# A change to a kernel

A Trainium2 kernel in Tile for eight cores. Each change is traced through the code before it is run; then its result is given, and at the end why.

## The inputs

From the reference program:

~~~python
D_MODEL = 1024
BATCH = 1
SEQ = 512
DEPTH = 2
GRID_W = 64
CTX_LEN = 256
N_MIXERS = 2
N_HEADS = 8
KV_HEADS = 2
GROUP = N_HEADS // KV_HEADS
HEAD_DIM = D_MODEL // N_HEADS
Q_DIM = N_HEADS * HEAD_DIM
KV_DIM = KV_HEADS * HEAD_DIM
AXIS_DIM = HEAD_DIM // 2
AXIS_PAIRS = AXIS_DIM // 2
ROPE_THETA = 10000.0
Q_BLOCK = 128
ATTN_SCALE = 1.0 / math.sqrt(HEAD_DIM)
POOL_WINDOWS = (2, 4, 8, 16)
POOL_GROUPS = len(POOL_WINDOWS)
POOL_CH = D_MODEL // POOL_GROUPS
D_FF = 2816
CONV_W = 3
N_MOD = 6
EPS = 1e-6
kernel_name = "hybrid_attn_pool_convffn_diffusion_trunk"
_drawn_inputs = setup_float32
def setup_float32(seed: int = 0) -> dict:
    key = jax.random.key(0)
    ks = jax.random.split(key, 32)
    f32 = jnp.float32
    n_attn = (DEPTH + N_MIXERS - 1) // N_MIXERS
    n_pool = DEPTH // N_MIXERS
    nrm = lambda k, shape, s: jax.random.normal(k, shape, f32) * s
    gain = lambda k, shape: 1.0 + 0.05 * jax.random.normal(k, shape, f32)
    return {
        "x": nrm(ks[0], (BATCH, SEQ, D_MODEL), 1.0),
        "c": nrm(ks[1], (BATCH, D_MODEL), 1.0),
        "ctx": nrm(ks[2], (BATCH, CTX_LEN, D_MODEL), 1.0),
        "c_ctx": nrm(ks[3], (D_MODEL,), 1.0),
        "w_mod": nrm(ks[4], (DEPTH, D_MODEL, N_MOD * D_MODEL), 0.5 * D_MODEL ** -0.5),
        "b_mod": nrm(ks[5], (DEPTH, N_MOD * D_MODEL), 0.02),
        "g_pre_mix": gain(ks[6], (DEPTH, D_MODEL)),
        "g_post_mix": gain(ks[7], (DEPTH, D_MODEL)),
        "g_pre_ffn": gain(ks[8], (DEPTH, D_MODEL)),
        "g_post_ffn": gain(ks[9], (DEPTH, D_MODEL)),
        "w_qkv": nrm(ks[10], (n_attn, D_MODEL, Q_DIM + 2 * KV_DIM), D_MODEL ** -0.5),
        "g_q": gain(ks[11], (n_attn, HEAD_DIM)),
        "g_k": gain(ks[12], (n_attn, HEAD_DIM)),
        "w_o": nrm(ks[13], (n_attn, Q_DIM, D_MODEL), Q_DIM ** -0.5),
        "w_pool": nrm(ks[14], (n_pool, POOL_GROUPS, POOL_CH, POOL_CH), POOL_CH ** -0.5),
        "b_pool": nrm(ks[15], (n_pool, POOL_GROUPS, POOL_CH), 0.02),
        "pool_scale": gain(ks[16], (n_pool, D_MODEL)),
        "w_up": nrm(ks[17], (DEPTH, D_MODEL, 2 * D_FF), D_MODEL ** -0.5),
        "conv_w": nrm(ks[18], (DEPTH, CONV_W, D_FF), CONV_W ** -0.5),
        "conv_b": nrm(ks[19], (DEPTH, D_FF), 0.02),
        "w_down": nrm(ks[20], (DEPTH, D_FF, D_MODEL), D_FF ** -0.5),
    }
def setup_float32(seed=0):
    import zlib
    import numpy as np
    out = dict(_drawn_inputs(seed))
    spreads = {}
    factors = {'g_pre_mix': 3.556,
     'g_post_mix': 2.795,
     'g_post_ffn': 2.804,
     'g_q': 8.0,
     'g_k': 8.0,
     'b_pool': 8.0,
     'pool_scale': 4.211,
     'conv_b': 8.0}
    for name, (base, spread) in spreads.items():
        noise = np.random.default_rng([zlib.crc32(name.encode()), seed]).standard_normal(out[name].shape)
        drawn = base * np.exp(spread * noise) if base else spread * noise
        out[name] = __import__('jax').numpy.asarray(drawn.astype(out[name].dtype))
    for name, factor in factors.items():
        out[name] = (out[name] * factor).astype(out[name].dtype)
    return out
def setup_inputs():
    return {k: jnp.asarray(v).astype(jnp.bfloat16) for k, v in setup_float32(0).items()}
~~~

## The kernel

This version passes the check below.

~~~python
import math
import ml_dtypes
import numpy as np
import concourse.bass as bass
from concourse import mybir
A = mybir.ActivationFunctionType
O = mybir.AluOpType
X = mybir.AxisListType
BF = mybir.dt.bfloat16
F16 = mybir.dt.float16
F32 = mybir.dt.float32
ALL = ("core_a", "core_b", "hbm")
RG = [list(range(8))]
EPS = 1e-6
SCALE = 1.0 / math.sqrt(128.0)
INFLIGHT = 4
WARM_A, WARM_B, WARM_C = 6, 5, 3
FFM = [(0, 128), (128, 128), (256, 96)]
def input_shard_spec():
    return {
        "x": (None, ALL, None),
        "ctx": (None, ALL, None),
        "c": (None, ALL),
        "c_ctx": (ALL,),
        "w_mod": (None, ALL, None),
        "conv_w": (None, None, ALL),
        "conv_b": (None, ALL),
    }
def _tables():
    inv = 10000.0 ** (-np.arange(32, dtype=np.float64) / 32)
    t = np.arange(512)
    ang = np.stack([(t // 64)[:, None] * inv, (t % 64)[:, None] * inv], axis=1)
    cos, sin = np.cos(ang), np.sin(ang)
    C = np.stack([cos, cos], axis=2).reshape(512, 128)
    S = np.stack([-sin, sin], axis=2).reshape(512, 128)
    rope = np.zeros((8, 128, 2, 96), np.float32)
    rope[:, :, 0, 64:] = 1.0
    for r in range(8):
        rope[r, :, 0, :64] = C[r * 64:(r + 1) * 64].T
        rope[r, :, 1, :64] = S[r * 64:(r + 1) * 64].T
    own = np.zeros((8, 128, 2, 4, 64), np.float32)
    halo = np.zeros((8, 128, 4, 64), np.float32)
    for r in range(8):
        for g, w in enumerate((2, 4, 8, 16)):
            for u in range(64):
                tt = r * 64 + u
                lo, hi = max(0, tt - w // 2), min(512, tt + w - w // 2)
                for s in range(lo, hi):
                    v = 1.0 / (hi - lo) - (1.0 if s == tt else 0.0)
                    rs, us = s // 64, s % 64
                    if rs == r:
                        own[r, us, 0, g, u] = v
                        own[r, 64 + us, 1, g, u] = v
                    elif us < 8:
                        halo[r, rs * 8 + us, g, u] = v
                    else:
                        halo[r, 64 + rs * 8 + us - 56, g, u] = v
    band = np.concatenate([own.reshape(8, 128, 512), halo.reshape(8, 128, 256)], axis=2)
    return rope, band.astype(np.float16)
def _consts16():
    ident = np.eye(128)
    perm = np.zeros((128, 128))
    for d in range(128):
        perm[d ^ 32, d] = 1.0
    p = np.arange(128)
    comb = (p[:, None] % 64 == p[None, :] % 64) / 1024.0
    combc = (p[:, None] % 32 == p[None, :] % 32) / 1024.0
    return np.concatenate([ident, perm, comb, combc], axis=1).astype(np.float16)
def kernel(tc, ins, outs):
    nc = tc.nc
    out = outs[0]
    V, S, G, T, SP = nc.vector, nc.scalar, nc.gpsimd, nc.tensor, nc.sync
    rope_np, band_np = _tables()
    rope_d = nc.inline_tensor(rope_np, name="rope_tab")
    band_d = nc.inline_tensor(band_np, name="band_tab")
    c16_d = nc.inline_tensor(_consts16(), name="c16_tab")
    pid = SP.partition_id()
    SYNC = mybir.DependencyInfo(mybir.DependencyClass.Sync, mybir.DependencyReason.DATA)
    with (
        tc.sbuf_pool(name="sb", bufs=1) as sb,
        tc.sbuf_pool(name="wk", bufs=1) as wk,
        tc.psum_pool(name="pp", bufs=1) as pp,
        tc.manual_schedule(),
    ):
        def bank(name):
            return pp.tile([128, 512], F32, name=name, tag="b", bufs=8)
        recent = []
        gates = []
        def gate(i):
            gates.append(i)
        def wload(dst, src):
            i = SP.dma_start(out=dst, in_=src)
            if len(recent) >= INFLIGHT:
                tc.add_manual_dep(i.ins, recent[-INFLIGHT].ins.name, SYNC, reason="bounded prefetch")
            while gates:
                tc.add_manual_dep(i.ins, gates.pop().ins.name, SYNC, reason="after the exchange")
            recent.append(i)
        cc = sb.tile([128, 2], BF, name="cc")
        S.dma_start(out=cc[:, 0:1], in_=ins["c"].rearrange("o p -> p o"))
        S.preload_act_table_set("natural_log_exp_and_others")
        eps = sb.tile([128, 1], F32, name="eps")
        V.memset(eps[:], EPS)
        zero = sb.tile([128, 1], F32, name="zero")
        V.memset(zero[:], 0.0)
        onesb = sb.tile([128, 128], BF, name="onesb")
        V.memset(onesb[:], 1.0)
        mean = sb.tile([128, 128], BF, name="mean")
        V.memset(mean[:], 1.0 / 128)
        warm = sb.tile([128, 512], BF, name="warm")
        V.memset(warm[:], 0.0)
        def warmup(n, b=None):
            b = bank("pw") if b is None else b
            for _ in range(n):
                T.matmul(b[:], warm[:, 0:128], warm[:], start=True, stop=True)
        xf = sb.tile([128, 512], BF, name="xf")
        cf = sb.tile([64, 512], BF, name="cf")
        wm0 = sb.tile([128, 6144], BF, name="wm0", tag="wm")
        c16 = sb.tile([128, 4, 128], F16, name="c16")
        SP.dma_start(out=cc[:, 1:2], in_=ins["c_ctx"][:].unsqueeze(1))
        wload(wm0[:, 0:1024], ins["w_mod"][0, :, 0:1024])
        wload(wm0[:, 1024:2048], ins["w_mod"][0, :, 1024:2048])
        S.dma_start(out=xf[0:64, :], in_=ins["x"][0, :, 0:512])
        SP.dma_start(out=xf[64:128, :], in_=ins["x"][0, :, 512:1024])
        S.dma_start(out=c16[:], in_=c16_d[:, :].rearrange("p (k f) -> p k f", k=4))
        SP.dma_start(out=cf[0:32, :], in_=ins["ctx"][0, :, 0:512])
        S.dma_start(out=cf[32:64, :], in_=ins["ctx"][0, :, 512:1024])
        pa = sb.tile([114, 128], BF, name="pa")
        pb = sb.tile([56, 128], BF, name="pb")
        cv = sb.tile([8, 352], BF, name="cv")
        brow = sb.tile([1, 1024], BF, name="brow")
        G.dma_start(out=pa[0:96, :], in_=ins["b_mod"].rearrange("l (k p) -> (l k) p", p=128))
        G.dma_start(out=pa[96:112, :], in_=ins["g_pre_mix"].rearrange("l (k p) -> (l k) p", p=128))
        G.dma_start(out=pa[112:113, :], in_=ins["g_q"][:, :])
        G.dma_start(out=pa[113:114, :], in_=ins["g_k"][:, :])
        wkv = sb.tile([128, 8, 512], BF, name="wkv", tag="wkv")
        wq = [sb.tile([128, 8, 512], BF, name=f"wq{hq}", tag=f"wdn10{hq}") for hq in range(2)]
        wq_r = ins["w_qkv"][0].rearrange("(j p) n -> p j n", p=128)
        def load_qkv():
            for q in range(1, 4):
                wload(wkv[:, 2 * q:2 * q + 2, :], wq_r[:, 2 * q:2 * q + 2, 1024:1536])
            SP.dma_start(out=rope[:], in_=rope_d[bass.ds(pid, 1)].rearrange("o p c t -> (o p) c t"))
            for hq in range(2):
                for q in range(4):
                    wload(wq[hq][:, 2 * q:2 * q + 2, :], wq_r[:, 2 * q:2 * q + 2, hq * 512:(hq + 1) * 512])
        def load_mod0():
            for q in range(4):
                wload(wm0[:, 2048 + q * 1024:3072 + q * 1024], ins["w_mod"][0, :, 2048 + q * 1024:3072 + q * 1024])
        wload(wkv[:, 0:2, :], wq_r[:, 0:2, 1024:1536])
        rope = sb.tile([128, 2, 96], F32, name="rope")
        band = sb.tile([128, 768], F16, name="band")
        wo = sb.tile([128, 8, 1024], BF, name="wo", tag="bigB")
        wup = [None] * 2
        wdn = [[None] * 3 for l in range(2)]
        wm1 = sb.tile([128, 6144], BF, name="wm1", tag="wm")
        wpl = sb.tile([128, 4, 2, 256], BF, name="wpl")
        def load_wo():
            wo_r = ins["w_o"][0].rearrange("(j p) n -> p j n", p=128)
            for q in range(8):
                wload(wo[:, q, :], wo_r[:, q, :])
        def load_pool():
            for g in range(0, 4, 2):
                wload(wpl[:, g:g + 2], ins["w_pool"][0, g:g + 2].rearrange("g (k p) e -> p g k e", p=128))
            SP.dma_start(out=band[:], in_=band_d[bass.ds(pid, 1)].rearrange("o p f -> (o p) f"))
        def load_mod1(qs):
            for q in qs:
                wload(wm1[:, q * 1024:(q + 1) * 1024], ins["w_mod"][1, :, q * 1024:(q + 1) * 1024])
        def load_up(l, qs=range(2)):
            wup[l] = wup[l] or sb.tile([128, 8, 2, 352], BF, name=f"wup{l}", tag="wup")
            r = ins["w_up"][l].rearrange("(j p) n -> p j n", p=128)
            for q in qs:
                for hv in range(2):
                    wload(wup[l][:, 4 * q:4 * q + 4, hv, :], r[:, 4 * q:4 * q + 4, bass.ds(pid * 352 + hv * 2816, 352)])
        def load_dn(l, m, qs=range(8)):
            r = ins["w_down"][l].rearrange("(r k) n -> k r n", k=352)
            o, n = FFM[m]
            tag = f"wdn{l}{m}" if l == 0 else ("bigA", "bigB", "wdn00")[m]
            if wdn[l][m]:
                t = None
            elif tag == "bigA":
                t = [sb.tile([128, 4, 1024], BF, name=f"wdn{l}{m}{i}", tag=f"wdn10{i}") for i in range(2)]
            else:
                w = sb.tile([128, 8, 1024], BF, name=f"wdn{l}{m}", tag=tag)
                t = [w[:, 0:4, :], w[:, 4:8, :]]
            wdn[l][m] = wdn[l][m] or t
            t = wdn[l][m]
            for q in qs:
                wload(t[q // 4][0:n, q % 4, :], r[o:o + n, q, :])
        ident, perm = c16[:, 0, :], c16[:, 1, :]
        cmb = sb.tile([128, 2, 128], F32, name="cmb")
        comb, combc = cmb[:, 0, :], cmb[:, 1, :]
        def rstd(dst, ms, bias=eps):
            n = dst.shape[0]
            S.activation(dst, ms, A.Ln, bias=bias[0:n, :])
            S.activation(dst, dst, A.Exp, scale=-0.5, bias=zero[0:n, :])
        def rstd_sqrt(dst, ms, bias=eps):
            S.activation(dst, ms, A.Sqrt, bias=bias[0:dst.shape[0], :])
            V.reciprocal(dst, dst)
        nothing = lambda *a: None
        def gather(dst, src, pattern):
            with tc.collective(replica_groups=RG, shared_outs=[dst], sems=1) as col:
                (recv,) = col.sems
                inc = col.remote_dma_broadcast_einops(dst, src, remote_sem=recv, repeat=pattern)
                col.wait_inc(recv, inc, acquire=[dst])
        pw = bank("pw")
        warmup(8, pw)
        sc = sb.tile([128, 2], F16, name="sc")
        e1 = sb.tile([128, 2], F32, name="e1")
        S.activation(e1[:], cc[:], A.Exp, scale=-1.0)
        V.tensor_scalar(e1[:], e1[:], 1.0, None, O.add)
        V.reciprocal(e1[:], e1[:])
        V.tensor_tensor(sc[:], e1[:], cc[:], O.mult)
        pm = bank("pm")
        for kj in range(16):
            T.matmul(pm[:, kj * 2:kj * 2 + 2], wm0[:, kj * 128:(kj + 1) * 128], sc[:], start=True, stop=True)
        mp = sb.tile([128, 32], F32, name="mp")
        gate(V.tensor_copy(mp[:], pm[:, 0:32]))
        load_qkv()
        ma = sb.tile([128, 8, 32], F32, name="ma")
        gather(ma[:], mp[:], "R p f -> S p R f")
        for i, n in enumerate(("g_post_mix", "g_pre_ffn", "g_post_ffn")):
            G.dma_start(out=pb[i * 16:(i + 1) * 16, :], in_=ins[n].rearrange("l (k p) -> (l k) p", p=128))
        G.dma_start(out=pb[48:56, :], in_=ins["pool_scale"].rearrange("l (k p) -> (l k) p", p=128))
        G.dma_start(out=cv[0:6, :], in_=ins["conv_w"].rearrange("l j f -> (l j) f"))
        G.dma_start(out=cv[6:8, :], in_=ins["conv_b"][:, :])
        G.dma_start(out=brow[:], in_=ins["b_pool"].rearrange("l g e -> l (g e)"))
        junkA = wk.tile([128, 512], BF, name="junkA")
        junkV = wk.tile([128, 512], BF, name="junkV")
        V.tensor_copy(cmb[:], c16[:, 2:4, :])
        r0 = sb.tile([128, 1], F32, name="r0")
        rc = sb.tile([64, 1], F32, name="rc")
        s2 = sb.tile([128, 1], F32, name="s2")
        sy = sb.tile([128, 1], F32, name="sy")
        ssc = sb.tile([64, 1], F32, name="ssc")
        ptp = bank("ptp")
        T.matmul(ptp[:, 0:114], pa[:], ident[0:114, 0:114], start=True, stop=True)
        S.activation(junkA[:], xf[:], A.Square, accum_out=sy[:])
        S.activation(junkA[0:64, :], cf[:], A.Square, accum_out=ssc[:])
        pst, pstc = bank("pst"), bank("pstc")
        T.matmul(pst[:, 0:1], comb, sy[:], start=True, stop=True)
        T.matmul(pstc[0:64, 0:1], combc[0:64, 0:64], ssc[:], start=True, stop=True)
        pcol = sb.tile([128, 114], F32, name="pcol")
        V.tensor_copy(pcol[:], ptp[:, 0:114])
        rstd(r0[:], pst[:, 0:1])
        bmod = pcol[:, 0:96].rearrange("p (l k j) -> p l k j", l=2, k=6)
        gpre = pcol[:, 96:112].rearrange("p (l j) -> p l j", l=2)
        m1 = sb.tile([128, 2, 8, 2], F32, name="m1")
        V.tensor_reduce(m1[:].rearrange("p k j v -> p (k j v)"), ma[:].rearrange("p r f -> p f r"), X.X, O.add)
        V.tensor_tensor(m1[:], m1[:], bmod[:, 0, 0:2, :].unsqueeze(3).to_broadcast([128, 2, 8, 2]), O.add)
        Gm = sb.tile([128, 2, 8], F32, name="Gm")
        V.scalar_tensor_tensor(Gm[:].rearrange("p v j -> p j v"), m1[:, 1, :, :], 1.0,
                               gpre[:, 0, :].unsqueeze(2).to_broadcast([128, 8, 2]), O.add, O.mult)
        def diag_of(r, n, name):
            d = wk.tile([128, 128], F16, name=name, tag=name)
            V.tensor_scalar(d[0:n, 0:n], ident[0:n, 0:n], r, None, O.mult)
            return d
        def transposed(b, src, n, d):
            for i in range(4):
                T.matmul(b[:, i * n:(i + 1) * n], src[0:n, i * 128:(i + 1) * 128], d[0:n, 0:n], start=True, stop=True)
        dx = diag_of(r0[:], 128, "dx")
        rstd(rc[:], pstc[0:64, 0:1])
        dc = diag_of(rc[:], 64, "dc")
        bx, bc = bank("bx"), bank("bc")
        transposed(bx, xf, 128, dx)
        transposed(bc, cf, 64, dc)
        warmup(WARM_A, pw)
        hT = sb.tile([128, 8, 96], F16, name="hT")
        t1 = wk.tile([128, 512], F32, name="t1", tag="t1")
        t2 = wk.tile([128, 512], F32, name="t2", tag="t2")
        for v, b, nt, o, t in ((0, bx, 64, 0, t1), (1, bc, 32, 64, t2)):
            n = 4 * nt * 2
            tv = t[:, 0:n].rearrange("p (h i t) -> p h i t", h=2, i=4)
            gb = Gm[:, v, :].rearrange("p (h i) -> p h i", h=2).unsqueeze(3).to_broadcast([128, 2, 4, nt])
            V.tensor_tensor(tv, b[:, 0:n].rearrange("p (i h t) -> p h i t", i=4, h=2), gb, O.mult)
            V.tensor_tensor(hT[:, :, o:o + nt], t[:, 0:n].rearrange("p (j t) -> p j t", j=8),
                            m1[:, 0, :, v].unsqueeze(2).to_broadcast([128, 8, nt]), O.add)
        nsx0 = sb.tile([128, 1], F32, name="nsx0")
        V.tensor_scalar(nsx0[:], pst[:, 0:1], -1.0, None, O.mult)
        bex0 = sb.tile([128, 1], F32, name="bex0")
        V.tensor_scalar(bex0[:], pst[:, 0:1], EPS, None, O.add)
        gq, gk = pcol[:, 112:113], pcol[:, 113:114]
        kown = sb.tile([128, 2, 96], F16, name="kown")
        vown = sb.tile([96, 256], BF, name="vown")
        kall = sb.tile([128, 8, 2, 96], F16, name="kall")
        vall = sb.tile([96, 8, 256], BF, name="vall")
        pk, pv_ = bank("pk"), bank("pv")
        for g in range(2):
            for j in range(8):
                T.matmul(pk[:, g * 96:(g + 1) * 96], wkv[:, j, g * 128:(g + 1) * 128], hT[:, j, :],
                         start=(j == 0), stop=(j == 7))
        rawk = wk.tile([128, 192], F16, name="rawk")
        V.tensor_scalar(rawk[:], pk[:, 0:192], gk, None, O.mult)
        sqk = wk.tile([128, 192], BF, name="sqk")
        S.activation(sqk[:], pk[:, 0:192], A.Square)
        psq = [bank("psq0"), bank("psq1")]
        def q_mm(heads):
            for h in heads:
                for j in range(8):
                    T.matmul(psq[h // 4][:, h % 4 * 64:h % 4 * 64 + 64], wq[h // 4][:, j, h % 4 * 128:h % 4 * 128 + 128],
                             hT[:, j, 0:64], start=(j == 0), stop=(j == 7))
        pkp, pko = bank("pkp"), bank("pko")
        for j in range(8):
            T.matmul(pv_[0:96, 0:256], hT[:, j, :], wkv[:, j, 256:512], start=(j == 0), stop=(j == 7))
        T.matmul(pkp[:, 0:192], perm, rawk[:], start=True, stop=True)
        T.matmul(pko[:, 0:192], mean[:], sqk[:], start=True, stop=True)
        q_mm(range(4))
        rsk = wk.tile([128, 192], F32, name="rsk")
        rstd(rsk[:], pko[:, 0:192])
        def rope_mul(t, src, which, nh, tt):
            V.tensor_tensor(t[:, 0:nh * tt].rearrange("p (h t) -> p h t", h=nh), src.rearrange("p (h t) -> p h t", h=nh),
                            rope[:, which, 0:tt].unsqueeze(1).to_broadcast([128, nh, tt]), O.mult)
        rope_mul(t1, rawk[:], 0, 2, 96)
        rope_mul(t2, pkp[:, 0:192], 1, 2, 96)
        V.tensor_tensor(t1[:, 0:192], t1[:, 0:192], t2[:, 0:192], O.add)
        S.copy(vown[:], pv_[0:96, 0:256])
        gqs = sb.tile([128, 1], F32, name="gqs")
        gate(V.tensor_tensor(kown[:].rearrange("p g t -> p (g t)"), t1[:, 0:192], rsk[:], O.mult))
        with tc.collective(replica_groups=RG, shared_outs=[kall[:], vall[:]], sems=2) as col:
            ks, vs = col.sems
            inc = col.remote_dma_broadcast_einops(kall[:], kown[:], remote_sem=ks, repeat="R p g t -> S p R g t")
            col.wait_inc(ks, inc, acquire=[kall[:]])
            inc = col.remote_dma_broadcast_einops(vall[:], vown[:], remote_sem=vs, repeat="R p f -> S p R f")
            col.wait_inc(vs, inc, acquire=[vall[:]])
        load_mod0()
        load_wo()
        load_up(0)
        load_dn(0, 0, range(6))
        V.tensor_scalar(gqs[:], gq, SCALE, None, O.mult)
        q16 = [sb.tile([128, 4, 64], F16, name=f"q16{i}") for i in range(2)]
        rq = [sb.tile([128, 2], F32, name=f"rq{i}") for i in range(2)]
        nrq = [sb.tile([128, 2], F32, name=f"nrq{i}") for i in range(2)]
        raws, pqps, sqqs = {}, {}, {}
        def q_perm(i):
            rawq = raws[i] = wk.tile([128, 256], F16, name="rawq", tag="rawq", bufs=2)
            V.tensor_scalar(rawq[:], psq[i][:, 0:256], gqs[:], None, O.mult)
            pqps[i] = bank("pqp")
            T.matmul(pqps[i][:, 0:256], perm, rawq[:], start=True, stop=True)
        def q_sq(i):
            sqq = sqqs[i] = wk.tile([128, 256], BF, name="sqq", tag="sqq", bufs=2)
            S.activation(sqq[:], psq[i][:, 0:256], A.Square)
        def q_rms(i):
            pqs = bank("pqs")
            for qt in range(2):
                T.matmul(pqs[:, qt:qt + 1], sqqs[i][:, qt * 128:(qt + 1) * 128], mean[:, 0:1], start=True, stop=True)
            rstd(rq[i][:], pqs[:, 0:2])
        def q_rope(i):
            rope_mul(t1, raws[i][:], 0, 4, 64)
            rope_mul(t2, pqps[i][:, 0:256], 1, 4, 64)
            V.tensor_tensor(q16[i][:].rearrange("p h t -> p (h t)"), t1[:, 0:256], t2[:, 0:256], O.add)
        def q_neg(i):
            V.tensor_scalar(nrq[i][:], rq[i][:], -1.0, None, O.mult)
        q_perm(0)
        q_sq(0)
        q_rms(0)
        q_rope(0)
        q_neg(0)
        pt2 = bank("pt2")
        T.matmul(pt2[:, 0:56], pb[:], ident[0:56, 0:56], start=True, stop=True)
        for m, (o, n) in enumerate(FFM):
            T.matmul(pt2[0:n, 64 + m * 8:72 + m * 8], cv[:, o:o + n], ident[0:8, 0:8], start=True, stop=True)
        pco2 = sb.tile([128, 56], F32, name="pco2")
        S.copy(pco2[:], pt2[:, 0:56])
        cvc = sb.tile([128, 3, 8], F32, name="cvc")
        S.copy(cvc[:, 0:2, :], pt2[:, 64:80].rearrange("p (m k) -> p m k", m=2))
        S.copy(cvc[0:96, 2, :], pt2[0:96, 80:88])
        gvec = pco2[:, 0:48].rearrange("p (n l j) -> p n l j", n=3, l=2)
        pscol = pco2[:, 48:56]
        ma2 = sb.tile([128, 8, 32], F32, name="ma2")
        pm2 = []
        def mod0_mm():
            pm2.append(bank("pm2"))
            for kj in range(32):
                T.matmul(pm2[0][:, kj:kj + 1], wm0[:, 2048 + kj * 128:2048 + (kj + 1) * 128], sc[:, 0:1], start=True, stop=True)
        def mod0_exchange():
            mp2 = sb.tile([128, 32], F32, name="mp2")
            S.copy(mp2[:], pm2[0][:, 0:32])
            gather(ma2[:], mp2[:], "R p f -> S p R f")
        def diag8(eng, col_ap, name):
            dd = wk.tile([128, 8, 128], F16, name="dd" + name, tag="ddp" if eng is G else "dd")
            eng.tensor_tensor(dd[:], ident.unsqueeze(1).to_broadcast([128, 8, 128]),
                              col_ap.unsqueeze(2).to_broadcast([128, 8, 128]), O.mult)
            return dd
        ddps = diag8(G, pscol, "ps")
        nbs, sms, Ps, sbk, dps, pTs, oTs = {}, {}, {}, {}, {}, {}, {}
        def scores(qt):
            sbk[qt] = (bank("sa"), bank("sb"))
            for hh in range(2):
                T.matmul(sbk[qt][hh][:, 0:384], q16[qt // 2][:, qt % 2 * 2:qt % 2 * 2 + 2, :], kall[:, 4 * hh:4 * hh + 4, qt // 2, :],
                         start=True, stop=True)
        def rowmax(qt, other=None, before_nb=None):
            steps = inv_sum(other) if other is not None else iter(())
            m = wk.tile([128, 2], F32, name="mx", tag="mx", bufs=4)
            for hh in range(2):
                V.tensor_reduce(m[:, hh:hh + 1], sbk[qt][hh][:, 0:384], X.X, O.max)
                next(steps, None)
            if before_nb:
                before_nb()
            n = wk.tile([128, 1], F32, name="nb", tag="nb", bufs=4)
            V.scalar_tensor_tensor(n[:], m[:, 0:1], m[:, 1:2], nrq[qt // 2][:, qt % 2:qt % 2 + 1], O.max, O.mult)
            nbs[qt] = n
            next(steps, None)
        def expo(qt):
            s = wk.tile([128, 2], F32, name="sm", tag="sm", bufs=4)
            p = wk.tile([128, 768], F16, name="P", tag="P", bufs=3)
            for hh in range(2):
                S.activation(p[:, hh * 384:(hh + 1) * 384], sbk[qt][hh][:, 0:384], A.Exp, scale=rq[qt // 2][:, qt % 2:qt % 2 + 1],
                             bias=nbs[qt][:], accum_out=s[:, hh:hh + 1])
            Ps[qt], sms[qt] = p, s
        def inv_sum(qt):
            s = sms[qt]
            ss = wk.tile([128, 1], F32, name="ss", tag="ss", bufs=2)
            V.tensor_tensor(ss[:], s[:, 0:1], s[:, 1:2], O.add)
            yield
            V.reciprocal(ss[:], ss[:])
            yield
            dps[qt] = wk.tile([128, 128], F16, name="dp", tag="dp", bufs=3)
            V.tensor_scalar(dps[qt][:], ident, ss[:], None, O.mult)
            yield
        pTb, pos = {}, {}
        def transp_mm(qt, nwarm=0):
            pTb[qt] = (bank("pt0"), bank("pt1"))
            if nwarm:
                warmup(nwarm, pTb[qt][0])
            for r in range(8):
                T.matmul(pTb[qt][r // 4][0:96, r % 4 * 128:(r % 4 + 1) * 128], Ps[qt][:, r * 96:(r + 1) * 96], dps[qt][:],
                         start=True, stop=True)
            pTs[qt] = [wk.tile([96, 4, 128], F16, name="pT", tag=f"pT{hh}", bufs=2) for hh in range(2)]
        def transp_ev(qt, hh):
            src = pTb[qt][hh][0:96, :].rearrange("p (r t) -> p r t", r=4)
            S.copy(pTs[qt][hh][:], src) if hh == 0 else V.tensor_copy(pTs[qt][hh][:], src)
        def pv_mm(qt):
            g = qt // 2
            po = bank("po")
            for r in range(8):
                T.matmul(po[:, 0:128], vall[:, r, g * 128:(g + 1) * 128], pTs[qt][r // 4][:, r % 4, :],
                         start=(r == 0), stop=(r == 7))
            pos[qt] = po
        def oT_of(qt):
            oTs[qt] = wk.tile([128, 2, 64], F16, name="oT", tag="oT", bufs=2)
            return oTs[qt][:].rearrange("p h t -> p (h t)")
        def o_ev(qt):
            S.copy(oT_of(qt), pos[qt][:, 0:128])
        def wo_part(qt):
            for cb in range(2):
                for hh in range(2):
                    for hf in range(2):
                        c0 = hf * 512 + cb * 256
                        T.matmul(psy[cb][hf * 64:(hf + 1) * 64, 0:256], oTs[qt][:, hh, :], wo[:, 2 * qt + hh, c0:c0 + 256],
                                 start=(qt == 0 and hh == 0), stop=(qt == 3 and hh == 1), tile_position=(0, 64 * hf))
        scores(0)
        q_mm(range(4, 8))
        scores(1)
        rowmax(0)
        expo(0)
        q_perm(1)
        q_sq(1)
        rowmax(1)
        expo(1)
        q_rope(1)
        warmup(3)
        q_rms(1)
        warmup(3)
        scores(2)
        scores(3)
        mod0_mm()
        rowmax(2, 0, lambda: q_neg(1))
        transp_mm(0, 3)
        expo(2)
        mod0_exchange()
        rowmax(3, 1)
        transp_ev(0, 0)
        transp_ev(0, 1)
        transp_mm(1, 2)
        expo(3)
        pv_mm(0)
        transp_ev(1, 0)
        for _ in inv_sum(2):
            pass
        transp_ev(1, 1)
        transp_mm(2, 1)
        o_ev(0)
        for _ in inv_sum(3):
            pass
        transp_ev(2, 0)
        transp_ev(2, 1)
        pv_mm(1)
        transp_mm(3)
        psy = [bank("psyA"), bank("psyB")]
        wo_part(0)
        transp_ev(3, 0)
        transp_ev(3, 1)
        m2 = sb.tile([128, 4, 8], F32, name="m2")
        V.tensor_reduce(m2[:].rearrange("p k j -> p (k j)"), ma2[:].rearrange("p r f -> p f r"), X.X, O.add)
        V.tensor_tensor(m2[:], m2[:], bmod[:, 0, 2:6, :], O.add)
        gg = sb.tile([128, 4, 8], F32, name="gg")
        V.tensor_tensor(gg[:, 0, :], m2[:, 0, :], gvec[:, 0, 0, :], O.mult)
        ddm0 = diag8(V, gg[:, 0, :], "m0")
        o_ev(1)
        pv_mm(2)
        wo_part(1)
        o_ev(2)
        pv_mm(3)
        o_ev(3)
        wo_part(2)
        def row_mm(dd, name):
            b = bank("row" + name)
            for h in range(2):
                T.matmul(b[h * 64:(h + 1) * 64, :], onesb[:, 0:64], dd[:, 4 * h:4 * h + 4, :], start=True, stop=True,
                         tile_position=(0, 64 * h))
            return b
        def row_of(dd, name, eng=None):
            b = row_mm(dd, name)
            r = sb.tile([128, 512], F32, name="row" + name, tag="row" + name[0], bufs=1)
            V.tensor_copy(r[:], b[:]) if eng is V else S.copy(r[:], b[:])
            return r
        rowm0 = row_of(ddm0, "m0", V)
        wo_part(3)
        V.tensor_tensor(gg[:, 1, :], m2[:, 3, :], gvec[:, 2, 0, :], O.mult)
        Gf0 = sb.tile([128, 8], F32, name="Gf0")
        V.scalar_tensor_tensor(Gf0[:], m2[:, 2, :], 1.0, gvec[:, 1, 0, :], O.add, O.mult)
        COLS = (slice(0, 256), slice(256, 512))
        def post(ps, ggrow, x, nsx, bex, apart, fill, mid=None, lnexp=False):
            t = wk.tile([128, 512], BF, name="tp", tag="t2")
            syy, sxt, stt = (wk.tile([128, 2], F32, name=n, tag=n, bufs=2) for n in ("syy", "sxt", "stt"))
            def dots(c, k):
                V.scalar_tensor_tensor(junkV[:, c], t[:, c], 2.0, x[:, c], O.mult, O.mult, accum_out=sxt[:, k:k + 1])
                S.activation(junkA[:, c], t[:, c], A.Square, accum_out=stt[:, k:k + 1])
            for cb, c in enumerate(COLS):
                S.activation(junkA[:, c], ps[cb][:, 0:256], A.Square, accum_out=syy[:, cb:cb + 1])
                V.tensor_tensor(t[:, c], ps[cb][:, 0:256], ggrow[:, c], O.mult)
                if apart:
                    dots(c, cb)
            if not apart:
                dots(slice(0, 512), 0)
            st, st2, st3 = bank("st"), bank("st2"), bank("st3")
            def sums(k):
                T.matmul(st[:, 0:1], comb, syy[:, k:k + 1], start=(k == 0), stop=(k == 1))
            def sums2(k, last):
                T.matmul(st2[:, 0:1], comb, sxt[:, k:k + 1], start=(k == 0), stop=last)
                T.matmul(st3[:, 0:1], comb, stt[:, k:k + 1], start=(k == 0), stop=last)
            fill = fill or [nothing] * 4
            sums(0)
            fill[0](None if apart else ps[0])
            if apart:
                sums2(0, False)
            fill[1](ps[0])
            sums(1)
            fill[2](ps[0])
            sums2(1 if apart else 0, True)
            fill[3](ps[0])
            ry = wk.tile([128, 1], F32, name="ry", tag="ry", bufs=2)
            inv = rstd if lnexp else rstd_sqrt
            inv(ry[:], st[:, 0:1], eps)
            if mid:
                mid(t, ry)
            u = wk.tile([128, 1], F32, name="u", tag="u", bufs=2)
            V.tensor_scalar(u[:], st3[:, 0:1], ry[:], st2[:, 0:1], O.mult, O.add)
            V.scalar_tensor_tensor(u[:], u[:], ry[:], nsx[:], O.mult, O.max)
            rn = wk.tile([128, 1], F32, name="rn", tag="rn", bufs=2)
            inv(rn[:], u[:], bex)
            def advance():
                n = sb.tile([128, 1], F32, name="nsx", tag="nsx", bufs=2)
                V.tensor_tensor(n[:], nsx[:], u[:], O.subtract)
                b = sb.tile([128, 1], F32, name="bex", tag="bex", bufs=2)
                V.tensor_tensor(b[:], bex[:], u[:], O.add)
                return n, b
            return t, ry, rn, advance
        def resid(t, ry, xres, name):
            xn = sb.tile([128, 512], F32, name="xr" + name, tag="xr", bufs=2)
            V.scalar_tensor_tensor(xn[:], t[:], ry[:], xres[:], O.mult, O.add)
            return xn
        psrow = sb.tile([128, 1024], F16, name="psrow")
        psr = []
        def fill_psr(b):
            for h in range(2):
                psr.append(bank("psr"))
                T.matmul(psr[h][:], onesb[:], ddps[:, 4 * h:4 * h + 4, :], start=True, stop=True)
            warmup(2, b)
        def dummy(n):
            return lambda b: warmup(n, b)
        ta = post(psy, rowm0, xf, nsx0, bex0, False, (nothing, dummy(1), fill_psr, dummy(3)), lnexp=True)
        def ffn(l, tup, xres, xbf, gcol, shcol, after_h, fill, after_a):
            t, ryp, rn, advance = tup
            d = wk.tile([128, 128], F16, name="dx", tag="dx")
            S.activation(d[:], ident, A.Copy, scale=rn[:])
            d2 = wk.tile([128, 128], F16, name="d2", tag="dc")
            V.tensor_scalar(d2[:], ident, rn[:], ryp[:], O.mult, O.mult)
            bt = [bank("bf0"), bank("bf1"), bank("bf2")]
            js = [[0], [4], [1, 5], [2, 3, 6, 7]]
            def tr(i, second):
                k = min(i, 2)
                o = (i - k) * 128
                T.matmul(bt[k][:, o:o + 128], (t if second else xbf)[:, i * 128:(i + 1) * 128], (d2 if second else d)[:],
                         start=second, stop=not second)
            for i in range(4):
                tr(i, True)
                tr(i, False)
            hp = [sb.tile([128, len(j), 64], BF, name=f"h{l}{k}", tag=f"h{k}") for k, j in enumerate(js)]
            hall = [sb.tile([128, 8, len(j), 64], BF, name=f"hall{l}{k}", tag=f"hall{k}") for k, j in enumerate(js)]
            with tc.collective(replica_groups=RG, shared_outs=[x[:] for x in hall], sems=4) as col:
                for k, jj in enumerate(js):
                    for n, j in enumerate(jj):
                        hf, i = j // 4, j % 4
                        o = max(i - 2, 0) * 128 + hf * 64
                        src = bt[min(i, 2)][:, o:o + 64]
                        if k < 3:
                            V.tensor_scalar(hp[k][:, n, :], src, gcol[:, j:j + 1], shcol[:, j:j + 1], O.mult, O.add)
                        else:
                            last = S.activation(hp[k][:, n, :], src, A.Identity, scale=gcol[:, j:j + 1], bias=shcol[:, j:j + 1])
                for k in range(4):
                    inc = col.remote_dma_broadcast_einops(hall[k][:], hp[k][:], remote_sem=col.sems[k],
                                                          repeat="R p a t -> S p R a t")
                    col.wait_inc(col.sems[k], inc, acquire=[hall[k][:]])
            gate(last)
            after_h()
            xin = resid(t, ryp, xres, f"f{l}")
            sums = advance()
            pg = [None] * 3
            pv = [None] * 3
            def up(ps, m, gv, k):
                o, n = FFM[m]
                for n_, j in enumerate(js[k]):
                    T.matmul(ps[0:n, :], wup[l][:, j, gv, o:o + n], hall[k][:, :, n_, :],
                             start=(k == 0), stop=(k == 3 and n_ == 3))
            warmup(WARM_B)
            for m in range(3):
                pg[m] = bank(f"pg{m}")
            for k in range(3):
                for m in range(3):
                    up(pg[m], m, 0, k)
            fill[0]()
            gs = []
            for m, (o, n) in enumerate(FFM):
                w = lambda k: cvc[0:n, m, l * 3 + k:l * 3 + k + 1]
                up(pg[m], m, 0, 3)
                g = wk.tile([128, 512], F32, name="gs", tag="gs", bufs=3)
                S.activation(g[0:n, :], pg[m][0:n, :], A.Identity, scale=w(1), bias=cvc[0:n, m, 6 + l:7 + l])
                V.scalar_tensor_tensor(g[0:n, 1:512], pg[m][0:n, 0:511], w(0), g[0:n, 1:512], O.mult, O.add)
                V.scalar_tensor_tensor(g[0:n, 0:511], pg[m][0:n, 1:512], w(2), g[0:n, 0:511], O.mult, O.add)
                gs.append(g)
            for m, (o, n) in enumerate(FFM):
                S.activation(gs[m][0:n, :], gs[m][0:n, :], A.Silu)
            S.preload_act_table_set("sqrt_and_others")
            fill[2]()
            aall = [sb.tile([128, 8, 64], BF, name=f"aall{l}{m}", tag=f"aall{m}") for m in range(3)]
            with tc.collective(replica_groups=RG, shared_outs=[x[:] for x in aall], sems=3) as col:
                for m, (o, n) in enumerate(FFM):
                    pv[m] = bank(f"pv{m}")
                    for k in range(4):
                        up(pv[m], m, 1, k)
                    a = sb.tile([128, 8, 64], BF, name=f"a{l}{m}", tag=f"a{m}")
                    last = V.tensor_tensor(a[0:n].rearrange("p s t -> p (s t)"), gs[m][0:n, :], pv[m][0:n, :], O.mult)
                    inc = col.remote_dma_broadcast_einops(aall[m][0:n], a[0:n], remote_sem=col.sems[m],
                                                          rearrange="R p S t -> S p R t")
                    col.wait_inc(col.sems[m], inc, acquire=[aall[m][0:n]])
            gate(last)
            after_a()
            fill[3]()
            py = [bank("pyA"), bank("pyB")]
            for m, (o, n) in enumerate(FFM):
                if m == 2:
                    fill[4](xin)
                order = [(r, cb) for r in range(8) for cb in range(2)] if m < 2 else [(r, cb) for cb in range(2) for r in range(8)]
                for r, cb in order:
                    for hf in range(2):
                        c0 = hf * 512 + cb * 256
                        T.matmul(py[cb][hf * 64:(hf + 1) * 64, 0:256], aall[m][0:n, r, :],
                                 wdn[l][m][r // 4][0:n, r % 4, c0:c0 + 256],
                                 start=(m == 0 and r == 0), stop=(m == 2 and r == 7), tile_position=(0, 64 * hf))
            return py, xin, sums
        m3 = sb.tile([128, 6, 8], F32, name="m3")
        Gm1 = sb.tile([128, 8], F32, name="Gm1")
        Gf1 = sb.tile([128, 8], F32, name="Gf1")
        ma3 = sb.tile([128, 8, 16], F32, name="ma3")
        ma4 = sb.tile([128, 8, 24], F32, name="ma4")
        wps = sb.tile([128, 4, 2, 256], F16, name="wps", tag="wkv")
        brp = sb.tile([1, 1024], F16, name="brp")
        rows, dds = {}, {}
        def after_h0():
            load_dn(0, 0, range(6, 8))
            load_dn(0, 1)
            load_dn(0, 2)
            load_mod1((1, 2))
            load_pool()
            load_mod1((3, 4, 5))
            dds["f0"] = diag8(V, gg[:, 1, :], "f0")
            S.preload_act_table_set("silu_and_others")
            for h in range(2):
                S.copy(psrow[:, h * 512:(h + 1) * 512], psr[h][:])
        def fill00():
            rows["f0"] = row_of(dds["f0"], "f0")
            V.tensor_tensor(brp[:], brow[:], psrow[0:1, :], O.mult)
        mp3 = [sb.tile([128, 8 * n], F32, name=f"mp3{n}") for n in (2, 3)]
        def mod1(k0, n):
            b = bank("pm3")
            for kj in range(8 * n):
                c0 = (k0 * 8 + kj) * 128
                T.matmul(b[:, kj:kj + 1], wm1[:, c0:c0 + 128], sc[:, 0:1], start=True, stop=True)
            return S.copy(mp3[n - 2][:], b[:, 0:8 * n])
        def after_a0():
            pass
        x1b = wk.tile([128, 512], BF, name="x1b", tag="xb", bufs=2)
        def keep_x1(xin):
            S.copy(x1b[:], xin[:])
        py0, x1, sums0 = ffn(0, ta, xf, xf, Gf0[:], m2[:, 1, :], after_h0, (fill00, nothing, nothing, nothing, keep_x1), after_a0)
        xw = wk.tile([128, 512], BF, name="xw", tag="xb", bufs=2)
        def mid0(t, ry):
            V.scalar_tensor_tensor(xw[:], t[:], ry[:], x1b[:], O.mult, O.add)
        tb = post(py0, rows["f0"], x1b, *sums0, True, (dummy(1), lambda b: mod1(1, 2), dummy(1), dummy(6)), mid0)
        xn = sb.tile([128, 512], BF, name="xn")
        V.tensor_scalar(xn[:], xw[:], tb[2][:], None, O.mult)
        halo = sb.tile([128, 2, 512], BF, name="halo")
        with tc.collective(replica_groups=RG, shared_outs=[ma3[:], halo[:]], sems=2) as col:
            mrecv, recv = col.sems
            inc3 = col.remote_dma_broadcast_einops(ma3[:], mp3[0][:], remote_sem=mrecv, repeat="R p f -> S p R f")
            inc = 0
            for e in range(2):
                for h in range(2):
                    p0 = h * 64 + e * 56
                    inc += col.remote_dma_broadcast_einops(halo[e * 64:(e + 1) * 64, h, :], xn[p0:p0 + 8, :],
                                                           remote_sem=recv, repeat="R p f -> S (R p) f")
            col.wait_inc(mrecv, inc3, acquire=[ma3[:]])
            col.wait_inc(recv, inc, acquire=[halo[:]])
        bown = band[:, 0:512].rearrange("p (h g t) -> p h g t", h=2, g=4)
        bhal = band[:, 512:768].rearrange("p (g t) -> p g t", g=4)
        pt = bank("pt")
        def pool_mm(own):
            for j in range(8):
                h, i, g = j // 4, j % 4, j // 2
                T.matmul(pt[:, j * 64:(j + 1) * 64], xn[:, i * 128:(i + 1) * 128] if own else halo[:, h, i * 128:(i + 1) * 128],
                         bown[:, h, g, :] if own else bhal[:, g, :], start=own and j == 0, stop=not own and j == 7)
        pool_mm(True)
        gate(mod1(3, 3))
        gather(ma4[:], mp3[1][:], "R p f -> S p R f")
        load_up(1)
        load_dn(1, 0, range(4))
        warmup(2)
        pv = psrow[:].rearrange("p (g e) -> p g e", g=4)
        def scale_pool(g):
            V.tensor_tensor(wps[:, g], wpl[:, g], pv[:, g].unsqueeze(1).to_broadcast([128, 2, 256]), O.mult)
        scale_pool(0)
        scale_pool(2)
        def mods(k0, n, ma):
            V.tensor_reduce(m3[:, k0:k0 + n, :].rearrange("p k j -> p (k j)"), ma[:].rearrange("p r f -> p f r"), X.X, O.add)
            V.tensor_tensor(m3[:, k0:k0 + n, :], m3[:, k0:k0 + n, :], bmod[:, 1, k0:k0 + n, :], O.add)
        mods(1, 2, ma3)
        V.tensor_tensor(gg[:, 2, :], m3[:, 2, :], gvec[:, 0, 1, :], O.mult)
        V.scalar_tensor_tensor(Gm1[:], m3[:, 1, :], 1.0, gpre[:, 1, :], O.add, O.mult)
        dds["m1"] = dd = wk.tile([128, 8, 128], F16, name="ddm1", tag="dd")
        for j in range(8):
            S.activation(dd[:, j, :], ident, A.Copy, scale=gg[:, 2, j:j + 1])
        scale_pool(1)
        scale_pool(3)
        pool_mm(False)
        warmup(3)
        pld = [sb.tile([128, 2, 2, 64], BF, name=f"pld{g2}") for g2 in range(2)]
        for g2 in range(2):
            V.tensor_tensor(pld[g2][:], pt[:].rearrange("p (h g k t) -> p g h k t", h=2, g=2, k=2)[:, g2],
                            Gm1[:].rearrange("p (h g k) -> p g h k", h=2, g=2)[:, g2].unsqueeze(3).to_broadcast([128, 2, 2, 64]), O.mult)
        x2 = resid(tb[0], tb[1], x1, "b")
        sums1 = tb[3]()
        pyp = [bank("pypA"), bank("pypB")]
        for g2 in range(2):
            for k in range(3):
                for h in range(2):
                    g = 2 * h + g2
                    o = pyp[g2][h * 64:(h + 1) * 64, 0:256]
                    if k == 0:
                        T.matmul(o, onesb[0:1, 0:64], brp[:, g * 256:(g + 1) * 256], start=True, stop=False,
                                 tile_position=(0, 64 * h))
                    else:
                        T.matmul(o, pld[g2][:, h, k - 1, :], wps[:, g, k - 1, :], start=False, stop=(k == 2),
                                 tile_position=(0, 64 * h))
            if g2 == 0:
                rows["m1"] = row_of(dds["m1"], "m1")
        def mid1(t, ry):
            mods(3, 3, ma4)
            V.tensor_tensor(gg[:, 3, :], m3[:, 5, :], gvec[:, 2, 1, :], O.mult)
            V.scalar_tensor_tensor(Gf1[:], m3[:, 4, :], 1.0, gvec[:, 1, 1, :], O.add, O.mult)
        tcx = post(pyp, rows["m1"], xw, *sums1, False, (dummy(1), dummy(1), dummy(3), dummy(3)), mid1)
        def fill11():
            rows["f1"] = row_of(dds["f1"], "f1")
        def after_h1():
            load_dn(1, 0, range(4, 8))
            load_dn(1, 1)
            load_dn(1, 2)
            S.preload_act_table_set("silu_and_others")
            dds["f1"] = diag8(V, gg[:, 3, :], "f1")
        py1, x3, _ = ffn(1, tcx, x2, xw, Gf1[:], m3[:, 3, :], after_h1, (fill11, nothing, nothing, nothing, nothing), nothing)
        t = wk.tile([128, 512], F32, name="tl", tag="t2")
        syl = wk.tile([128, 2], F32, name="syl", tag="syy", bufs=2)
        for cb, c in enumerate(COLS):
            S.activation(junkA[:, c], py1[cb][:, 0:256], A.Square, accum_out=syl[:, cb:cb + 1])
            V.tensor_tensor(t[:, c], py1[cb][:, 0:256], rows["f1"][:, c], O.mult)
        ps = bank("st")
        for k in range(2):
            T.matmul(ps[:, 0:1], comb, syl[:, k:k + 1], start=(k == 0), stop=(k == 1))
        ry = wk.tile([128, 1], F32, name="ryl", tag="ry", bufs=2)
        rstd_sqrt(ry[:], ps[:, 0:1])
        xo = [sb.tile([128, 256], BF, name=f"xo{pc}") for pc in range(2)]
        xall = [sb.tile([128, 8, 256], BF, name=f"xall{pc}", tag=("hall3", "wkv")[pc]) for pc in range(2)]
        with tc.collective(replica_groups=RG, shared_outs=[x[:] for x in xall], sems=2) as col:
            for pc in range(2):
                c = slice(pc * 256, (pc + 1) * 256)
                V.scalar_tensor_tensor(xo[pc][:], t[:, c], ry[:], x3[:, c], O.mult, O.add)
                inc = col.remote_dma_broadcast_einops(xall[pc][:], xo[pc][:], remote_sem=col.sems[pc], repeat="R p f -> S p R f")
                col.wait_inc(col.sems[pc], inc, acquire=[xall[pc][:]])
        for pc in range(2):
            for h in range(2):
                (SP if h == 0 else S).dma_start(
                    out=out[0, :, h * 512 + pc * 256:h * 512 + pc * 256 + 256].rearrange("(r t) f -> t r f", r=8),
                    in_=xall[pc][h * 64:(h + 1) * 64, :, :])
~~~

## The check

Each version is built for the chip and then run in the instruction-level simulator with its race detector on. The run must end, and the outputs must be finite and agree with the reference within bounds. A version can fail by a data race, a semaphore race, a deadlock, NaN or inf, wrong values, a read of memory that it has not written, or a refusal by the build. The simulator fills memory that was never written with NaN and refuses most reads of bytes that still belong to an earlier tile. Tile gives a tile its slot at its first write; tiles of one tag take their slots in the order in which the code first writes them, while other ready work may be reordered; a deadlock over slots is found when the kernel is built. The race detector takes semaphore waits and drains, with what follows from them, as order. Queue order serves between TensorE's matmuls and transposes, except in the row-tile case below; on another engine it does not order a compute instruction's write after an earlier compute instruction's read, whatever the distance. It also counts as data races, when nothing orders them, two engines on one PSUM bank and 32-partition quadrant, reads included; two matmuls from different row tiles of one tiling mode into one bank and quadrant; and two Pool instructions in which different Q7 cores both read or both write the same 16 partitions, the cores being counted from each operand's start partition. A wait on an engine's compute instruction covers its earlier compute instructions. Most reads of SBUF or PSUM bytes last written under another tensor's name are refused, padding included.

## Change 1, to the kernel above

~~~diff
--- before.py
+++ after.py
@@ -3,6 +3,7 @@
 import numpy as np
 import concourse.bass as bass
 from concourse import mybir
+from concourse.libnrt import get_dma_mask_from_physical, logical_to_physical_core_id
 A = mybir.ActivationFunctionType
 O = mybir.AluOpType
 X = mybir.AxisListType
@@ -798,14 +799,26 @@
         rstd_sqrt(ry[:], ps[:, 0:1])
         xo = [sb.tile([128, 256], BF, name=f"xo{pc}") for pc in range(2)]
         xall = [sb.tile([128, 8, 256], BF, name=f"xall{pc}", tag=("hall3", "wkv")[pc]) for pc in range(2)]
+        for pc in range(2):
+            c = slice(pc * 256, (pc + 1) * 256)
+            V.scalar_tensor_tensor(xo[pc][:], t[:, c], ry[:], x3[:, c], O.mult, O.add)
         with tc.collective(replica_groups=RG, shared_outs=[x[:] for x in xall], sems=2) as col:
+            for arm in tc.SwitchCoreId([mybir.EngineType.Pool], n=128):
+                rank = arm.logical % 8
+                base = arm.logical - rank
+                node = arm.pa.phys - logical_to_physical_core_id(arm.logical, 0)
+                root = logical_to_physical_core_id(base, 0) + node
+                for pc in range(2):
+                    col.remote_dma(xall[pc][:, rank, :], xo[pc][:], remote_sem=col.sems[pc], pid=root % 8,
+                                   routing_id=arm.pa.rid, dma_engine_mask=get_dma_mask_from_physical(arm.pa.phys, root))
+                if rank == 0:
+                    peers = [logical_to_physical_core_id(base + r, 0) + node for r in range(8)]
+                    inc = sum(get_dma_mask_from_physical(p, root).bit_count() for p in peers)
+                    for pc in range(2):
+                        col.wait_inc(col.sems[pc], inc, acquire=[xall[pc][:]])
+        with tc.If(pid == 0):
             for pc in range(2):
-                c = slice(pc * 256, (pc + 1) * 256)
-                V.scalar_tensor_tensor(xo[pc][:], t[:, c], ry[:], x3[:, c], O.mult, O.add)
-                inc = col.remote_dma_broadcast_einops(xall[pc][:], xo[pc][:], remote_sem=col.sems[pc], repeat="R p f -> S p R f")
-                col.wait_inc(col.sems[pc], inc, acquire=[xall[pc][:]])
-        for pc in range(2):
-            for h in range(2):
-                (SP if h == 0 else S).dma_start(
-                    out=out[0, :, h * 512 + pc * 256:h * 512 + pc * 256 + 256].rearrange("(r t) f -> t r f", r=8),
-                    in_=xall[pc][h * 64:(h + 1) * 64, :, :])
+                for h in range(2):
+                    SP.dma_start(
+                        out=out[0, :, h * 512 + pc * 256:h * 512 + pc * 256 + 256].rearrange("(r t) f -> t r f", r=8),
+                        in_=xall[pc][h * 64:(h + 1) * 64, :, :])
~~~

### Trace

1. The diff, hunk by hunk.
- The import adds `get_dma_mask_from_physical` and `logical_to_physical_core_id`, which are host-side names.
- Both `V.scalar_tensor_tensor(xo[pc]...)` writes move ahead of the collective, with the same operands.
- `remote_dma_broadcast_einops` into `xall[pc]` becomes one `col.remote_dma` per `pc` into `xall[pc][:, rank, :]` of a single core, inside `tc.SwitchCoreId([Pool], n=128)`.
- `wait_inc` moves into the arms with `rank == 0`, with an `inc` built from DMA masks.
- The four output DMAs move under `tc.If(pid == 0)`, and all go on SP. Tags "hall3" and "wkv", the shapes and the two semaphores stay.

2. The VectorE moves. Does anything between the old and new place write what they read? `t`, `ry` and `x3` are all written earlier: `t` by the COLS loop, `ry` by `rstd_sqrt`, and `x3` by `resid` inside `ffn(1, ...)`. For pc=0, c is 0:256; for pc=1, c is 256:512. Each `xo[pc]` is its own [128, 256] BF tile, written once. All operands are in SBUF, and `ry[:]` is a [128,1] fp32 scalar. Tile still makes each send wait for its own `xo[pc]`. Closed.

3. Slots of `xall`. Is an old reader still live? "hall3" last held the second ffn's `hall13`, [128, 8, 4, 64] BF = 4096 bytes per partition; `xall[0]` needs 8*256*2 = 4096 as well. "wkv" held wkv (8192 bytes) and then `wps` (4096), last read by the `pyp` matmuls; `xall[1]` needs 4096. The readers of `hall13` are the `up(pv[m], ...)` matmuls, which precede `py1`, on which `t` depends. A remote writer must know that core 0 is past those reads. `shared_outs=[x[:] for x in xall]` still names both tiles with the same group, so the collective's ready signalling is still requested. The printed lines do not show how that signal is made when the only remote writes stand in switch arms.

4. The destinations, by hand. For logical core 0: rank 0, base 0, destination `xall[pc][:, 0, :]`. For core 3: rank 3, base 0, `xall[pc][:, 3, :]`. For core 7: rank 7, `xall[pc][:, 7, :]`. Source and destination are both [128, 256]. The eight columns are disjoint and fill all of `xall` on the root, the same R placement as "R p f -> S p R f". `root` is computed from `base`, so all eight name the same core. For cores 8 and up, base is 8 and so on; in a run of eight those arms are not taken.

5. The semaphores. Each core sends once on each of `sems[0]` and `sems[1]`. The root's target for each is the sum over r=0..7 of the bit count of the mask from `peers[r]` to `root`, and each sender passes the mask from `arm.pa.phys` to `root`. With `node` the offset of this physical layout, `peers[rank]` equals `arm.pa.phys`, so the masks agree term by term. The Trainium skill's DMA page says that each participating engine posts a +1 after its data and that only the full count proves that the data landed; a sum of one per mask engine follows that form. Whether `col.remote_dma` posts exactly that count lies in lines not shown. Cores 1 to 7 receive no increments and execute no wait, so no wait is left short on them.

6. Repeated waits at build. There are 128 arms; those with logical 0, 8, ..., 120 call `wait_inc` on both semaphores, 16 calls each in the text. Only one arm runs per core. Whether the builder counts them as alternatives is not printed. This remains a build risk and is not a finding.

7. The read on the root. `xall[pc][h * 64:(h + 1) * 64, :, :]` is read by SP. For pc=0, h=0 the destination is columns 0:256; pc=0, h=1 gives 512:768; pc=1, h=0 gives 256:512; pc=1, h=1 gives 768:1024. Together these are all 1024 columns, with 8*64 = 512 rows. `acquire=[xall[pc][:]]` on the Pool wait gives Tile the dependency for the SP DMA. `pid` comes from `SP.partition_id()`, and the conditional body now contains only SP instructions, so moving the S pair to SP is consistent with that register. Whether the other engines need the value is not shown.

8. What do the other seven cores write to `out`? Before the change, the four DMAs ran unconditionally, so each core filled its own 512 x 1024 `out`. Now on core 1 `pid == 0` is false, and no other line of the kernel has `out` as a destination. The same holds on cores 4 and 7. `input_shard_spec` shards inputs only; nothing printed says that `out` is one buffer shared by all cores, and the old code had every core write every row of it, which fits a replicated output per core. With eight separate outputs, seven keep the simulator's fill of NaN, while the check demands finite outputs. If instead only the first core's output is compared, or `out` is one common buffer, step 7 shows it fully written with the right rows.

9. PSUM and neighbours. No bank changes. The removed broadcasts take their two `wait_inc` calls with them; on cores 1 to 7 nothing reads `xall` afterwards, so no consumer there has lost its wait.

10. Weighing. The transfer, columns, counts and reads on the root agree. The riskiest place is the conditional store: seven of eight cores leave `out` unwritten. Behind it stand the 16 conditional `wait_inc` calls and the `If` on an SP value, which the build might refuse. The forecast is that the outputs of the non-root cores come back as NaN, with a pass the main alternative if only the first core's output counts.

Verdict before the run: it produces NaN or inf (chance of passing: 40 in 100).

### Result

The version passed the check.

## Why change 1 passed

A near version read memory that it had not written, or went out of bounds:

~~~text
concourse.bass_interp.WorkerFailure: Worker process crashed during simulation: 3 (exit code 1), 4 (exit code 1), 5 (exit code 1), 6 (exit code 1), 7 (exit code 1)
Worker 3 raised RuntimeError: Attempt to read data for sbuf tensor xall0_1561 (id: 217) accessed memory that's potentially conflicting with
- hall13_1301 (line 599, id: 195)
(The other workers' errors are in this exception's `raised`, and on stderr.)
~~~

From that version to this one:

~~~diff
--- before.py
+++ after.py
@@ -817,7 +817,8 @@
                     for pc in range(2):
                         col.wait_inc(col.sems[pc], inc, acquire=[xall[pc][:]])
-        for pc in range(2):
-            for h in range(2):
-                (SP if h == 0 else S).dma_start(
-                    out=out[0, :, h * 512 + pc * 256:h * 512 + pc * 256 + 256].rearrange("(r t) f -> t r f", r=8),
-                    in_=xall[pc][h * 64:(h + 1) * 64, :, :])
+        with tc.If(pid == 0):
+            for pc in range(2):
+                for h in range(2):
+                    SP.dma_start(
+                        out=out[0, :, h * 512 + pc * 256:h * 512 + pc * 256 + 256].rearrange("(r t) f -> t r f", r=8),
+                        in_=xall[pc][h * 64:(h + 1) * 64, :, :])
~~~

The easiest place to break was the output read. After the change only the root receives data: each core sends to `xall[pc][:, rank, :]` with `pid=root % 8`, so the eight senders fill the eight columns of core 0's `xall`. On cores 1 to 7 nothing writes `xall`; with tag "hall3" its first tile takes over the slot of `hall13`.

`with tc.If(pid == 0):` holds all four stores, so only the core that received the data reads it. In the near version the same four stores ran on every core, two of them on S; the move to SP does not change which bytes are read. Worker 3's message names the pair: a read of `xall0_1561` conflicting with `hall13_1301`. Workers 3 to 7 crashed, and the others are not listed; why some of these are missing is not shown. The rule is the check's: most reads of bytes last written under another tensor's name are refused. `xall[1]` over `wps` would likely meet it too. In the kernel before the change the "R p f -> S p R f" broadcast filled `xall` on every core.

On core 0 the SP stores wait because `acquire=[xall[pc][:]]` binds later reads to the count; after the join they wait for the largest total announced by any arm. That the run passed shows that stores by core 0 alone satisfy the check; the printed lines do not show how `out` is held on the other cores.

On a chip. No chip run of this version is shown, and a pass in the simulator leaves that open.

The trace in hindsight. Step 8 went wrong. It had two readings of `out` and took eight separate buffers, all inspected, because "the old code had every core write every row of it". Identical writes by all cores fit a common or once-read output equally well, and `input_shard_spec` speaks of inputs only. The printed code favours neither reading. What it does show is that the author stored exactly where `xall` is complete, under `pid == 0`, and step 7 had already found all 512 rows and 1024 columns written there. Step 10 then ranked the unsettled reading first.

Step 7 also speaks of a "Pool wait": `wait_inc` executes nothing here, and it is the later SP reads that wait. Step 5's "receive no increments and execute no wait" on cores 1 to 7 overlooks that every announced count is waited for at the end of the kernel, and that the join pads the other arms up to the largest total, so that this wait is met there. Step 10's "16 conditional `wait_inc` calls" are 16 per semaphore, 32 in all, as step 6 counts them. Step 9 saw that only core 0 reads `xall`, but no step says that without the `If` the reads on the other cores would be refused. Step 3 names only the `up(pv[m], ...)` matmuls as readers of `hall13`; `up(pg[m], m, 0, 3)` reads it too, likewise before `py1`.

To carry over. When a broadcast to all cores becomes a send to one root, check that every later read of the receive buffer is confined to that root, since elsewhere the buffer's slot still holds the earlier tile's bytes.
